# A change to a kernel

A Trainium2 kernel in Tile. Each change is traced through the code before it is run; then its result is given, and at the end why.

## The inputs

From the reference program:

~~~python
D_MODEL = 1024
BATCH = 1
SEQ = 1024
DEPTH = 1
CTX_LEN = 256
GRID_W = 64
ROPE_THETA = 10000.0
NORM_EPS = 1e-6
Q_BLOCK = 128
A_HEADS = 4
A_HEAD_DIM = 64
A_WIDTH = A_HEADS * 2 * A_HEAD_DIM
B_HEADS = 8
B_NOPE = 64
B_ROPE = 32
B_VDIM = 64
B_Q_RANK = 256
B_KV_RANK = 128
B_WIDTH = B_HEADS * B_VDIM
MIX_WIDTH = A_WIDTH + B_WIDTH
IN_WIDTH = 3 * A_WIDTH + B_Q_RANK + B_KV_RANK + B_ROPE
SPLIT_POINTS = (A_WIDTH, 2 * A_WIDTH, 3 * A_WIDTH, 3 * A_WIDTH + B_Q_RANK,
                3 * A_WIDTH + B_Q_RANK + B_KV_RANK)
FFN_HIDDEN = -(-8 * D_MODEL // (3 * 256)) * 256
kernel_name = "hybrid_diffattn_mla_dit_layer"
_drawn_inputs = setup_inputs
def setup_inputs(seed: int = 0) -> dict:
    key = jax.random.key(seed)
    ks = jax.random.split(key, 17)
    f32 = jnp.float32
    def nrm(k, shape, scale):
        return jax.random.normal(k, shape, f32) * scale
    return {
        "x": nrm(ks[0], (BATCH, SEQ, D_MODEL), 1.0),
        "c": nrm(ks[1], (BATCH, D_MODEL), 1.0),
        "ctx": nrm(ks[2], (BATCH, CTX_LEN, D_MODEL), 1.0),
        "c_ctx": nrm(ks[3], (D_MODEL,), 1.0),
        "w_ada": nrm(ks[4], (DEPTH, D_MODEL, 6 * D_MODEL), 0.5 * D_MODEL ** -0.5),
        "b_ada": nrm(ks[5], (DEPTH, 6 * D_MODEL), 0.01),
        "w_in": nrm(ks[6], (DEPTH, D_MODEL, IN_WIDTH), D_MODEL ** -0.5),
        "q_a_norm": 1.0 + nrm(ks[7], (DEPTH, B_Q_RANK), 0.05),
        "kv_a_norm": 1.0 + nrm(ks[8], (DEPTH, B_KV_RANK), 0.05),
        "w_q_up": nrm(ks[9], (DEPTH, B_Q_RANK, B_HEADS * (B_NOPE + B_ROPE)), B_Q_RANK ** -0.5),
        "w_kv_up": nrm(ks[10], (DEPTH, B_KV_RANK, B_HEADS * (B_NOPE + B_VDIM)), B_KV_RANK ** -0.5),
        "diff_lambda": nrm(ks[11], (DEPTH, 4, A_HEAD_DIM), 0.1),
        "diff_subln": 1.0 + nrm(ks[12], (DEPTH, 2 * A_HEAD_DIM), 0.05),
        "w_out": nrm(ks[13], (DEPTH, MIX_WIDTH, D_MODEL), MIX_WIDTH ** -0.5),
        "w_ffn_in": nrm(ks[14], (DEPTH, D_MODEL, 2 * FFN_HIDDEN), D_MODEL ** -0.5),
        "w_ffn_out": nrm(ks[15], (DEPTH, FFN_HIDDEN, D_MODEL), FFN_HIDDEN ** -0.5),
        "final_norm": 1.0 + nrm(ks[16], (D_MODEL,), 0.05),
    }
def setup_inputs(seed=0):
    import zlib
    import numpy as np
    out = dict(_drawn_inputs(seed))
    spreads = {}
    factors = {'b_ada': 4.618,
     'q_a_norm': 8.0,
     'kv_a_norm': 8.0,
     'w_q_up': 2.994,
     'diff_lambda': 5.509,
     'diff_subln': 6.459}
    for name, (base, spread) in spreads.items():
        noise = np.random.default_rng([zlib.crc32(name.encode()), seed]).standard_normal(out[name].shape)
        drawn = base * np.exp(spread * noise) if base else spread * noise
        out[name] = __import__('jax').numpy.asarray(drawn.astype(out[name].dtype))
    for name, factor in factors.items():
        out[name] = (out[name] * factor).astype(out[name].dtype)
    return out
~~~

## The kernel

This version passes the check below. Parts that the changes do not touch are left out, as marked.

~~~python
from contextlib import ExitStack
import numpy as np
import concourse.bass as bass
import concourse.tile as tile
from concourse import mybir
from concourse.masks import make_identity
from concourse._compat import with_exitstack
F32 = mybir.dt.float32
F32R = mybir.dt.float32r
AF = mybir.ActivationFunctionType
ALU = mybir.AluOpType
AX = mybir.AxisListType
PSUM = bass.MemoryType.PSUM
DRAM = bass.MemoryType.DRAM
P = 128
D = 1024
KD = D // P
NL = 1024
NC = 256
NT = NL + NC
HA = 4
HB = 8
QRANK = 256
# ... lines 24 to 30 stand in the diff
EPS = 1e-6
LAM_INIT = 0.2
SCALE_A = 64 ** -0.5
SCALE_B = 96 ** -0.5
SLICES = ((0, 512), (512, 512), (1024, 256))
class Op:
    def __init__(self, engine, time, deps, prio, name, args):
        self.engine, self.time, self.prio, self.name, self.args = engine, time, prio, name, args
        self.deps = [d for d in deps if d is not None]
def schedule(ops, near=0.0):
    for i, o in enumerate(ops):
        o.index, o.left, o.users = i, len(o.deps), []
        for d in o.deps:
            d.users.append(o)
    free, ready = {}, {}
    def put(o):
        at = max((d.end + (0.06 if d.engine == o.engine else 0.22) for d in o.deps), default=0.0)
        ready.setdefault(o.engine, []).append((at, o))
    for o in ops:
        if not o.left:
            put(o)
    while True:
        best = None
        for engine, waiting in ready.items():
            if waiting:
                f = free.get(engine, 0.0)
                soon = max(f, min(at for at, _ in waiting)) + near
                at, o = min((w for w in waiting if w[0] <= soon), key=lambda w: (w[1].prio, w[1].index))
                if best is None or max(f, at) < best[0]:
                    best = max(f, at), at, o
        if best is None:
            return max(o.end for o in ops)
        start, at, o = best
# ... lines 64 to 70 left out
PRIO = {'mod': 60.0, 'sum_mod': 0.0, 'TA': 4.8, 'TB': 7.5, 'lagA': 1.5, 'lagB': 0.0, 'near': 0.1, 'Alatent0': 0, 'Acontext': 1, 'Alatent1': 1.5, 'Amax_latent0': 1, 'Amax_context': 1.5, 'Amax_latent1': 2.5, 'Aexp0': 2.5, 'Aexp1': 4, 'Atranspose': 0, 'Ahigh': 0.5, 'Alow': 1, 'Asum': 2, 'Blatent0': 0, 'Bcontext': 1, 'Blatent1': 1.5, 'Bmax_latent0': 1, 'Bmax_context': 1.5, 'Bmax_latent1': 2.5, 'Bexp0': 2.5, 'Bexp1': 4, 'Btranspose': 0, 'Bhigh': 0.5, 'Blow': 1, 'Bsum': 2, 'factor': 6, 'weigh': 6, 'combine': 6, 'inverse': 6, 'normalise': 6, 'square': 0, 'diagonal': 0, 'load': 0, 'out': 0}
def attention_graph(prio=PRIO):
    ops = []
    base = [0.0]
    def op(engine, time, deps, name, *args, kind=None, late=0.0):
        o = Op(engine, time, deps, base[0] + late + prio[kind or name], name, args)
        ops.append(o)
        return o
    slots, order = {}, {}
    def slot(tag, bufs):
        got = slots.setdefault(tag, [])
        return got[-bufs] if len(got) >= bufs else None
# ... lines 83 to 85 left out
    T = []
    scored = {}
    loads, evac, stats, spreads = {}, {}, [], []
    def after(tag, o):
        if tag in order:
            o.deps.append(order[tag])
        order[tag] = o
        return o
    def block(n, A):
        nonlocal x
        u, qh, b, j = n
# ... lines 97 to 99 left out
        first = op("PE", 0.86 * w, need + [x[0]], "latent", n, 0, kind=k + "latent0")
        ctx_ = op("PE", 0.43 * w, need + x, "context", n, kind=k + "context")
        second = op("PE", 0.86 * w, need + [x[1]], "latent", n, 1, kind=k + "latent1")
        mc = op("DVE", 0.6, [ctx_], "max_context", n, kind=k + "max_context")
        m0 = op("DVE", 1.13, [first], "max_latent", n, 0, kind=k + "max_latent0")
# ... lines 105 to 109 left out
        for i, l in enumerate((l0, l1)):
            x.append(after("exp", op("ACT", 1.3, [l, slot(*tags[i])], "exp", n, i, kind=k + f"exp{i}")))
            slots[tags[i][0]].append(None)
        scored[u, qh, j] = (first, second, ctx_)
# ... lines 114 to 120 left out
        for i in range(2):
            f = op("DVE", 0.08, [x[i]], "inverse", n, i)
            done.append(op("Pool", 1.31, [f], "normalise", n, i))
        return done
    def chunk(c, ready, A):
        nonlocal acc_free
        k = "A" if A else "B"
        kc = c[3]
        t = after("T", op("PE", 0.436, ready + (T[-2] if len(T) > 1 else []), "transpose", c, kind=k + "transpose"))
# ... lines 130 to 132 left out
        T.append([h, l])
        sh = op("PE", 0.43 if A else 0.215, [h, acc_free if kc == 0 else None] + low_sum[-1:], "sum_high", c, kind=k + "sum")
        low_sum.append(op("PE", 0.215, [l, sh], "sum_low", c, kind=k + "sum"))
        return t
    def finish(u, qh, j, A):
        nonlocal acc_free
        if A:
            acc_free = op("ACT", 0.478, low_sum[-1:], "evac_a", u, qh, kind="Ahigh")
            evac[u, qh] = acc_free
        else:
            a = op("ACT", 0.478, low_sum[-1:] + evac.get("cat", []), "evac_b", u, qh, j, kind="Bhigh")
            acc_free = op("DVE", 0.602, [a], "add_b", u, qh, j, kind="Blow")
            h = op("ACT", 0.52, [acc_free], "cat_high", u, qh, j, kind="Bhigh", late=5.0)
            evac["cat"] = [h, op("DVE", 0.6, [h], "cat_low", u, qh, j, kind="Blow", late=5.0)]
    def stat(h, qh):
        sq = op("Pool", 1.23, [evac[h, qh]] + [s[0] for s in stats[-1:]], "square", h, qh)
        s = after("T", op("PE", 0.43, [sq] + T[-2], "sums", h, qh, kind="square"))
        c = op("DVE", 0.15, [s], "keep_sums", h, qh, kind="square")
        T.append([c])
        stats.append((s, c))
    def spread(h, qh, root):
        d = op("Pool", 1.4, [root] + spreads[-1:], "diagonal", h, qh)
        s = after("T", op("PE", 0.86, [d] + T[-2], "spread", h, qh, kind="diagonal"))
        a = op("DVE", 0.66, [s], "apply", h, qh, kind="diagonal")
        T.append([a])
        spreads.append(s)
    units = [(u, qh, 0) for u in range(HA) for qh in range(2)]
    units += [(u, qh, j) for u in range(HA, 8) for qh in range(2) for j in range(2)]
    added, mods = [], {}
    rows = [(v, k) for v in (2, 3) for k in range(KD)]
    def modulation():
        v, k = rows.pop(0)
        ld = op("DMA", 4.0, [added[-2] if len(added) > 1 else None, x[1]], "load_mod", v, k, kind="load")
# ... lines 166 to 169 left out
        added.append(o)
        mods[v] = o
    def sum_mod(v):
        s = after("T", op("PE", 1.75, [mods[v]] + T[-2], "sum_mod", v, kind="sum_mod"))
        T.append([op("DVE", 0.1, [s], "keep_mod", v, kind="sum_mod")])
    vt_last, t, root = {}, 0.0, None
    for i, (u, qh, j) in enumerate(units):
        A = u < HA
        per = prio["TA"] * 4 if A else prio["TB"] * 2
        base[0] = t
        if j == 0:
            if qh == 0:
                loads[u] = op("DMA", 9.0 if u else 0.0, list(scored.get((u - 2, 1, 0 if u - 2 < HA else 1), ())) + [vt_last.get(u - 2)],
                              "load_kv", u, kind="load")
            loads[u, qh] = op("DMA", 5.0 if u + qh else 0.0, [o for jj in range(2) for o in scored.get((u - 1, qh, jj), ())],
                              "load_q", u, qh, kind="load")
        if not A:
            loads[u, qh, j] = op("DMA", 2.0, scored.get((u - 1 + qh, 1 - qh, j), ()) if u - 1 + qh >= HA else (),
                                 "load_rope", u, qh, j, kind="load")
        ready = []
        for b in range(4 if A else 2):
            base[0] = t + b * (prio["TA"] if A else prio["TB"])
            ready += block((u, qh, b, j), A)
        t += per
        lag = prio["lagA"] * prio["TA"] if A else prio["lagB"] * prio["TB"]
# ... lines 195 to 202 stand in the diff
                m = op("DVE", 0.3, [stats[-1][1]], "mean", kind="square")
                r = op("ACT", 2.8, [m], "root", kind="square")
                root = op("DVE", 0.3, [r], "inverse_root", kind="square")
            if root and kc in (2, 7) and len(spreads) < 8:
                spread(len(spreads) // 2, len(spreads) % 2, root)
        for tag in ("e1", "e"):
            slots[tag] = [o or last for o in slots.get(tag, ())]
        vt_last[u] = low_sum[-1]
        finish(u, qh, j, A)
        for _ in range((1, 1, 1, 2)[i % 4] if not A else 0):
# ... lines 213 to 225 stand in the diff
    ctx: ExitStack,
    tc: tile.TileContext,
    xT: bass.AP,
    cc: bass.AP,
    w_ada: bass.AP,
    vecs: bass.AP,
    w_in: bass.AP,
    w_q_up: bass.AP,
    w_kv_up: bass.AP,
    diff_lambda: bass.AP,
    w_out: bass.AP,
    w_ffn_in: bass.AP,
    w_ffn_out: bass.AP,
    ropeA: bass.AP,
    ropeB: bass.AP,
    outT: bass.AP,
):
    nc = tc.nc
    ACT, DVE, POOL, PE = nc.scalar, nc.vector, nc.gpsimd, nc.tensor
    dma = nc.sync.dma_start
    def pool(stack, name, side=None, space=None, bufs=1):
        kw = {}
        if side:
            kw["side"] = side
        if space is not None:
            kw["space"] = space
        if space is not DRAM:
            kw["reuse_waits"] = "tile"
        return stack.enter_context(tc.tile_pool(name=name, bufs=bufs, **kw))
    def f32(ap):
        return ap.bitcast(F32)
    def split(hi, lo, src, scale=None, act_hi=True, lo_eng=None):
        if scale is None:
            if act_hi:
                ACT.activation(hi, src, AF.Copy)
            else:
                DVE.tensor_copy(hi, src)
            (lo_eng or DVE).tensor_tensor(lo, src, f32(hi), ALU.subtract)
        else:
            ACT.activation(hi, src, AF.Copy, scale=scale)
            DVE.scalar_tensor_tensor(lo, src, scale, f32(hi), ALU.mult, ALU.subtract)
    const = pool(ctx, "const")
    ring = pool(ctx, "ring")
    dram = pool(ctx, "dram", space=DRAM)
    ident = const.tile([P, P], F32, name="ident")
    make_identity(nc, ident)
    ones = const.tile([P, P], F32, name="ones")
    POOL.memset(ones, 1.0)
    eps = const.tile([P, 1], F32, name="eps")
    POOL.memset(eps, EPS)
    modA = const.tile([P, 16, 2], F32, name="modA")
    modF = const.tile([P, 32], F32, name="modF")
    scF = const.tile([P, 8], F32, name="scF")
# ... lines 279 to 282 left out
    fnorm = const.tile([P, 8], F32, name="fnorm")
# ... lines 284 to 286 left out
    QA = [dram.tile([2, 2, 64, NL], F32, name=f"QA{h}") for h in range(HA)]
    KA = [dram.tile([2, 2, 64, NT], F32, name=f"KA{h}") for h in range(HA)]
    VA = [dram.tile([10, P, 256], F32, name=f"VA{h}") for h in range(HA)]
    QB = [dram.tile([2, 2, 64, NL], F32, name=f"QB{h}") for h in range(HB // 2)]
    QRD = dram.tile([HB, 2, 32, NL], F32, name="QRD")
# ... lines 292 to 294 left out
    def fetch_w(src, width, kk=8):
        wf = ring.tile([P, 8, P], F32, tag="wf", name="wf", bufs=2)
        wh = ring.tile([P, 8, P], F32R, tag="wh", name="wh", bufs=3)
        wl = ring.tile([P, 8, P], F32R, tag="wl", name="wl", bufs=3)
        wf, wh, wl = (t[:, :kk, :width] for t in (wf, wh, wl))
        dma(wf, src)
        return wh, wl, wf
    def load_w(src, width, kk=8):
        wh, wl, wf = fetch_w(src, width, kk)
        split(wh, wl, wf)
        return wh, wl
    def mm3(ps, wh, wl, xh, xl, kk, start=True, stop=True):
        n = 3 * kk
        i = 0
        for k in range(kk):
            for a, b in ((wh, xh), (wh, xl), (wl, xh)):
                PE.matmul(ps, a(k), b(k), start=start and i == 0, stop=stop and i == n - 1)
                i += 1
    def column_sums(ps, sq, n, first=True, last=True):
        for t in range(n // P):
            PE.matmul(ps[:, 2 * t:2 * t + 2], sq[:, t * P:(t + 1) * P], ones[:, 0:2], start=first, stop=last)
    def inverse_rms(rs, ps, count):
        ACT.activation(rs, ps.rearrange("p (t j) -> p t j", j=2)[:, :, 0], AF.Sqrt, bias=eps, scale=1.0 / count)
        DVE.reciprocal(rs, rs)
    def spread(ps, rs, dg, n, eng):
        for t in range(n // P):
            eng.tensor_scalar(dg[:, t * P:(t + 1) * P], ident, rs[:, t:t + 1], 1.0, ALU.mult, ALU.mult)
        PE.matmul(ps[:, :n], ones, dg[:, :n], start=True, stop=True)
# ... lines 323 to 327 left out
    hH = hpool.tile([P, KD, NT], F32R, name="hH")
    hL = hpool.tile([P, KD, NT], F32R, name="hL")
    mmp = pool(p2, "mm", space=PSUM)
    def mm_tile():
        return mmp.tile([P, 512], F32, tag="mm", name="mm", bufs=8)
# ... lines 333 to 337 left out
    dma(ct, cc.rearrange("(c p) -> c p", p=P))
    x = sp.tile([P, KD, NT], F32, name="x")
    lpr = f32(sp.tile([P, 2, KD, P], F32R, tag="wah", name="lpr", bufs=2)).rearrange("p a b c -> p (a b c)")
# ... lines 341 to 343 left out
    for k in range(KD):
        dma(x[:, k, :], xT[k * P:(k + 1) * P, :])
        if k == 1:
            dma(smalls, vecs.rearrange("(c p) -> c p", p=P))
            dma(lp, diff_lambda.rearrange("a b -> (a b)").partition_broadcast(P))
    def load_ada(k):
        was = []
        for i in range(2):
            was.append(sp.tile([P, KD, P], F32, tag="wa", name="wa", bufs=3))
            dma(was[i], w_ada.rearrange("(r p) c -> p r c", p=P)[:, :, i * D + k * P:i * D + (k + 1) * P])
        return was
    def ada_tiles():
        return [sp.tile([P, 2, KD, P], F32R, tag=tag, name=tag, bufs=2) for tag in ("wah", "wal")]
    def split_ada(wa, eng, eng2=None, between=None):
# ... lines 358 to 360 left out
        for i in range(2):
            if i and between:
                between()
            (i and eng2 or eng).tensor_tensor(wal[:, i], wa[i], f32(wah[:, i]), ALU.subtract)
# ... lines 365 to 367 left out
    st.enter_context(tc.manual_schedule(engines=ENGINES))
    was = [load_ada(0)]
    mixw = [fetch_w(mix_cols(i), P) for i in range(2)]
    was.append(load_ada(1))
    wkr = sp.tile([P, KD, 32], F32, name="wkr")
    dma(wkr, win_cols(1920, 32))
    was.append(load_ada(2))
    ACT.activation(ct, ct, AF.Silu)
    ctp = mm_tile()
    PE.transpose(ctp[:, 0:16], ct, ident[0:16, 0:16])
    DVE.tensor_copy(cT, ctp[:, 0:16])
    c4 = sp.tile([P, KD, 4], F32R, name="c4")
    cv = cT.rearrange("p (j r) -> p r j", j=2)
    split(c4[:, :, 0:2], c4[:, :, 2:4], cv, act_hi=False)
    sel = sp.tile([4, 2], F32, name="sel")
    for i in range(2):
        DVE.tensor_tensor(sel[:, i:i + 1], ident[0:4, i:i + 1], ident[0:4, i + 2:i + 3], ALU.add)
    def ada_part(w, i):
        for r in range(KD):
            PE.matmul(adp[0:4, 0:256], c4[:, r, :], w[i][:, :, r, :], start=r == 0 and i == 0, stop=r == KD - 1 and i == 1)
# ... lines 388 to 391 left out
    def ada_columns(k, row):
        for i in range(2):
            PE.matmul(adp[:, 256 + 2 * i:258 + 2 * i], row[:, i * P:(i + 1) * P], sel, start=True, stop=True)
        for i in range(2):
            DVE.tensor_scalar(modA[:, 8 * i + k, :], adp[:, 256 + 2 * i:258 + 2 * i], bT[:, 8 * i + k:8 * i + k + 1],
                              float(i), ALU.add, ALU.add)
    def modulate(k):
        for j, (t0, n) in ((0, (0, 512)), (0, (512, 512)), (1, (1024, 256))):
            sl = slice(t0, t0 + n)
            sh, sc, t = modA[:, k, j:j + 1], modA[:, 8 + k, j:j + 1], x[:, k, sl]
            DVE.scalar_tensor_tensor(t, t, sc, rstd[:, sl], ALU.mult, ALU.mult)
            ACT.activation(hH[:, k, sl], t, AF.Identity, bias=sh)
        for j, (t0, n) in ((0, (0, 1024)), (1, (1024, 256))):
            sl = slice(t0, t0 + n)
            DVE.scalar_tensor_tensor(hL[:, k, sl], x[:, k, sl], modA[:, k, j:j + 1], f32(hH[:, k, sl]),
                                     ALU.add, ALU.subtract)
# ... lines 408 to 410 left out
    acc = dg = room[:, 0:NT]
    sqs = room[:, NT:NT + 640], lpr[:, 640:1280]
    halves = slice(0, 640), slice(640, NT)
    for k in range(KD):
        for sq, sl in zip(sqs, halves):
            sq = sq if k else acc[:, sl]
# ... lines 417 to 450 left out
    for i, (t0, n) in enumerate(SLICES):
        rb = mm_tile()
# ... lines 453 to 467 left out
    def group(k, part):
        for ps, (b, i) in zip(lows, low):
# ... lines 470 to 493 left out
    p2.enter_context(tc.manual_schedule(engines={mybir.EngineType.PE}))
# ... lines 495 to 498 left out
        ps = mm_tile()[:m, :n]
# ... lines 500 to 505 left out
    def rope(ps, m, t0, n, cos, sin, mask):
        t1, sh = stage("t1")[:m, :n], stage("sh")[:m, :n]
# ... lines 508 to 513 left out
    def spill(src, m, n, dst_hi, dst_lo, scale=None):
# ... lines 515 to 540 left out
        ps = mm_tile()
# ... lines 542 to 560 left out
    for j, (ps, (b, i)) in enumerate(zip(lows, low)):
# ... lines 562 to 564 left out
        sqs[b, i] = (bp.tile([P, 512], F32, tag=tag, name="sq", bufs=1) if tag else stage("sh"))[:, :n]
# ... lines 566 to 570 left out
        ps = mm_tile()
# ... lines 572 to 580 left out
    def up_weights():
        for k in range(2):
            wf = ring.tile([P, 8, P], F32, tag="wf", name="wf", bufs=2).rearrange("p a b -> p (a b)")[:, 0:768]
            dma(wf, w_q_up[k * P:(k + 1) * P, :])
            split(wqH[:, k, :], wqL[:, k, :], wf)
        wf = ring.tile([P, 8, P], F32, tag="wf", name="wf", bufs=2).rearrange("p a b -> p (a b)")
# ... lines 587 to 592 left out
        t0, n = SLICES[i]
# ... lines 594 to 608 left out
                l = bp.tile([P, 512], F32R, tag=f"nl{b}", name="nl", bufs=1)[:, :n]
# ... lines 610 to 612 left out
    def up_tasks(i):
        t0, n = SLICES[i]
        tsl = slice(t0, t0 + n)
        cn, kn = [], []
        got = [low_norm(i, (0,), kvgain, kn)]
# ... lines 618 to 647 left out
        ks = [lambda b=b: kn_(b) for b in range(4)] + [lambda t=t: vn(t) for t in range(n // P)]
        got.append(None)
        while ks or qs:
            got += ks[:2] + qs[:1]
            ks, qs = ks[2:], qs[1:]
# ... lines 653 to 656 left out
    ahead = []
# ... lines 658 to 661 left out
    for i, (t0, n) in enumerate(SLICES):
        ps = mm_tile()[:64, :n]
# ... lines 664 to 695 left out
        for i, (t0, n) in enumerate(SLICES):
# ... lines 697 to 718 left out
    def load_q(u, qh):
        qt = (at if qh else at0).tile([P, 2, 2, 512], F32R, tag="qt", name="qt", bufs=1)
        sl = slice(qh * 512, qh * 512 + 512)
# ... lines 722 to 768 left out
    lps = pool(pS, "lps", space=PSUM)
    at = pool(p3b, "att")
    S = lps.tile([P, 2 * NT], F32, name="S")
# ... lines 772 to 780 left out
    class Attention:
        def __init__(self):
            self.kv, self.qd, self.e, self.s, self.T, self.ph, self.pl, self.acc = kv, qd, {}, {}, {}, {}, {}, {}
            self.qr, self.wo, self.wm, self.mod = {}, {}, {}, {}
            self.p3e = ExitStack()
            self.epool = pool(self.p3e, "epool")
            self.ms = at.tile([P, HA * 8], F32, name="ms")
            self.KR = at.tile([P, NT], F32R, name="KRt")
            for s in range(2):
                dma(f32(self.KR[64 * s:64 * s + 64, :]), KRD.rearrange("s f t -> (s f) t"))
# ... lines 791 to 800 left out
        def load_rope(self, u, qh, j):
            qr = at.tile([P, 512], F32R, tag="qr", name="qr", bufs=2)
            for s in range(4):
                dma(f32(qr[32 * s:32 * s + 32, :]), QRD[2 * (u - HA) + j, s // 2, :, qh * 512:qh * 512 + 512])
            self.qr[u, qh, j] = qr
        def jobs(self, n):
# ... lines 807 to 809 left out
            if u < HA:
                cs = slice(b * P, (b + 1) * P)
                return [[(qt[:, i, s, cs], kt[:, i, :]) for s in range(2)] for i in range(2)]
            got = []
            for i in range(2):
                cs = slice((2 * b + i) * P, (2 * b + i + 1) * P)
                got.append([(qt[:, j, s, cs], kt[:, j, :]) for s in range(2)] + [(self.qr[u, qh, j][:, cs], self.KR)])
            return got
        def scores(self, n, i, segs, banks):
            job = self.jobs(n)[i]
            for seg in segs:
                c0, k0, w = SEG[i][seg]
                for s, (q, k) in enumerate(job):
                    m = PE.matmul(S[:, c0:c0 + w], q, k[:, k0:k0 + w], start=s == 0, stop=s == len(job) - 1)
                    on_banks(m, banks, PE)
# ... lines 825 to 829 left out
        def max_context(self, n):
            sl = S[:, NL:NL + 512].rearrange("p (j c) -> p j c", j=2)
            on_banks(DVE.tensor_reduce(self.stats(n)[1], sl, AX.X, ALU.max, negate=True), {2}, DVE)
        def max_latent(self, n, i):
            sl = S[:, i * (NT + 256):i * (NT + 256) + NL]
            on_banks(DVE.tensor_reduce(self.stats(n)[0][:, i:i + 1], sl, AX.X, ALU.max, negate=True), BANKS[i], DVE)
# ... lines 836 to 838 left out
        def exp(self, n, i):
# ... lines 840 to 850 left out
            m = ACT.activation(e, S[:, i * NT:(i + 1) * NT], AF.Exp, bias=self.s[n][0][:, i:i + 1], accum_out=total)
            on_banks(m, {2} | BANKS[i], ACT)
        def factor(self, n):
            u, qh, b, j = n
            l1, l2 = l1st[:, u * 8 + qh * 4 + b:u * 8 + qh * 4 + b + 1], self.s[n][2][:, 1:2]
            DVE.reciprocal(l2, l2)
            DVE.scalar_tensor_tensor(l2, l2, l1, nlam, ALU.mult, ALU.mult)
        def weigh(self, n):
            POOL.tensor_scalar(self.e[n, 1], self.e[n, 1], self.s[n][2][:, 1:2], 1.0, ALU.mult, ALU.mult)
        def combine(self, n):
            POOL.tensor_tensor(self.e[n, 0], self.e[n, 0], self.e[n, 1], ALU.add)
        def inverse(self, n, i):
            DVE.reciprocal(self.s[n][2][:, i:i + 1], self.s[n][2][:, i:i + 1])
        def normalise(self, n, i):
            POOL.tensor_scalar(self.e[n, i], self.e[n, i], self.s[n][2][:, i:i + 1], 1.0, ALU.mult, ALU.mult)
        def transpose(self, c):
            u, qh, j, kc = c
            self.T[c] = lps.tile([P, 512], F32, tag="T", name="T", bufs=2)
            for b in range(4):
                e = self.e[(u, qh, b, 0), 0] if u < HA else self.e[(u, qh, b // 2, j), b % 2]
                PE.transpose(self.T[c][:, b * P:(b + 1) * P], e[:, kc * P:(kc + 1) * P], ident)
        def high(self, c):
            self.ph[c] = at.tile([P, 512], F32R, tag="ph", name="ph", bufs=3)
            ACT.activation(self.ph[c], self.T[c], AF.Copy)
        def low(self, c):
            self.pl[c] = at.tile([P, 512], F32R, tag="pl", name="pl", bufs=3)
            DVE.tensor_tensor(self.pl[c], self.T[c], f32(self.ph[c]), ALU.subtract)
        def sum_high(self, c):
            u, qh, j, kc = c
            if kc == 0:
                self.acc[u, qh, j] = lps.tile([P, 512], F32, tag="acc", name="acc", bufs=1)
            vt = self.kv[u][1]
            vs = (slice(0, P), slice(P, 2 * P)) if u < HA else (slice(j * P, (j + 1) * P),)
            for i, v in enumerate(vs):
                PE.matmul(self.acc[u, qh, j], vt[:, kc, v], self.ph[c], start=kc == 0 and i == 0, stop=False)
        def sum_low(self, c):
            u, qh, j, kc = c
            v = slice(j * P, (j + 1) * P) if u >= HA else slice(0, P)
            PE.matmul(self.acc[u, qh, j], self.kv[u][1][:, kc, v], self.pl[c], start=False, stop=kc == 9)
        def evac_a(self, u, qh):
            ACT.activation(oT[:, u, qh * 512:qh * 512 + 512], self.acc[u, qh, 0], AF.Copy)
        def halves(self, u, j):
            return slice(64 * j, 64 * j + 64), slice(64 - 64 * j, 128 - 64 * j)
        def evac_b(self, u, qh, j):
            mine, other = self.halves(u, j)
            self.o = at.tile([P, 512], F32, tag="otmp", name="otmp", bufs=1)
            ACT.activation(self.o[mine, :], self.acc[u, qh, j][other, :], AF.Copy)
        def add_b(self, u, qh, j):
            mine, other = self.halves(u, j)
            DVE.tensor_tensor(self.o[mine, :], self.acc[u, qh, j][mine, :], self.o[mine, :], ALU.add)
# ... lines 901 to 904 left out
        def cat_low(self, u, qh, j):
            DVE.tensor_tensor(self.cat(u, qh, j, 1), self.o[self.halves(u, j)[0], :],
                              f32(self.cat(u, qh, j, 0)), ALU.subtract)
        def square(self, h, qh):
            o = oT[:, h, qh * 512:qh * 512 + 512]
            self.sq = at.tile([P, 512], F32, tag="sq", name="sq", bufs=1)
            POOL.tensor_tensor(self.sq, o, o, ALU.mult)
        def sums(self, h, qh):
            self.T["s"] = lps.tile([P, 512], F32, tag="T", name="T", bufs=2)
            column_sums(self.T["s"], self.sq, 512)
        def keep_sums(self, h, qh):
            DVE.tensor_copy(self.ms[:, h * 8 + qh * 4:h * 8 + qh * 4 + 4],
                            self.T["s"][:, 0:8].rearrange("p (t j) -> p t j", j=2)[:, :, 0])
        def mean(self):
            DVE.scalar_tensor_tensor(l1st, l1st, EPS * P, l1st, ALU.mult, ALU.mult)
            DVE.tensor_tensor(self.ms, self.ms, l1st, ALU.add)
        def root(self):
            ACT.activation(self.ms, self.ms, AF.Sqrt, scale=1.0 / P)
        def inverse_root(self):
            DVE.reciprocal(self.ms, self.ms)
        def diagonal(self, h, qh):
            self.dg = at.tile([P, 512], F32, tag="sq", name="dg", bufs=1)
            for t in range(4):
                r = self.ms[:, h * 8 + qh * 4 + t:h * 8 + qh * 4 + t + 1]
                POOL.tensor_scalar(self.dg[:, t * P:(t + 1) * P], ident, r, 1.0, ALU.mult, ALU.mult)
        def spread(self, h, qh):
            self.T["s"] = lps.tile([P, 512], F32, tag="T", name="T", bufs=2)
            PE.matmul(self.T["s"], ones, self.dg, start=True, stop=True)
        def apply(self, h, qh):
            o = oT[:, h, qh * 512:qh * 512 + 512]
            DVE.scalar_tensor_tensor(o, o, subln, self.T["s"], ALU.mult, ALU.mult)
        def load_mod(self, v, k):
            self.wm[v, k] = ring.tile([P, 8, P], F32, tag="wf", name="wm", bufs=2).rearrange("p a b -> p (a b)")
            dma(self.wm[v, k], w_ada[k * P:(k + 1) * P, (2 + v) * D:(3 + v) * D])
        def weigh_mod(self, v, k, half):
            sl = slice(half * 512, half * 512 + 512)
            if v not in self.mod:
                tag = ("wh", "wl")[v % 2]
                self.mod[v] = f32(ring.tile([P, 8, P], F32R, tag=tag, name="mod", bufs=3)).rearrange("p a b -> p (a b)")
            to = self.wm[v, k] if k else self.mod[v]
            POOL.tensor_scalar(to[:, sl], self.wm[v, k][:, sl], cT[:, k:k + 1], 1.0, ALU.mult, ALU.mult)
        def add_mod(self, v, k, half):
            sl = slice(half * 512, half * 512 + 512)
            POOL.tensor_tensor(self.mod[v][:, sl], self.mod[v][:, sl], self.wm[v, k][:, sl], ALU.add)
        def sum_mod(self, v):
            self.T["m"] = lps.tile([P, 512], F32, tag="T", name="T", bufs=2)
            column_sums(self.T["m"], self.mod[v], D)
        def keep_mod(self, v):
            DVE.tensor_tensor(modF[:, 8 * v:8 * v + 8], self.T["m"][:, 0:16].rearrange("p (t j) -> p t j", j=2)[:, :, 0],
                              bT[:, 16 + 8 * v:24 + 8 * v], ALU.add)
        def fetch_out(self, d):
            self.wo[d] = fetch_w(w_out.rearrange("(k p) c -> p k c", p=P)[:, :, d * P:(d + 1) * P], P)
        def high_out(self, d):
            ACT.activation(self.wo[d][0], self.wo[d][2], AF.Copy)
        def low_out(self, d):
            DVE.tensor_tensor(self.wo[d][1], self.wo[d][2], f32(self.wo[d][0]), ALU.subtract)
        def project(self, d):
            for k in range(4):
                for i, (a, b) in enumerate(((0, 0), (0, 1), (1, 0))):
                    m = PE.matmul(S[:, d * 512:d * 512 + 512], self.wo[d][a][:, k + 4, :], catB[0][:, k, b, 0:512],
                                  start=k == 0 and i == 0, stop=False)
                    on_banks(m, {d}, PE)
    def load_out(d):
        return load_w(w_out.rearrange("(k p) c -> p k c", p=P)[:, :, d * P:(d + 1) * P], P)
    catB = []
    em = Attention()
    ops = attention_graph()
    schedule(ops, PRIO["near"])
    ops.sort(key=lambda o: o.start)
    last_a = max(i for i, o in enumerate(ops) if o.name in ("exp", "combine", "transpose") and o.args[0][0] < HA)
    with tc.manual_schedule(engines=ENGINES):
        for i, o in enumerate(ops):
            getattr(em, o.name)(*o.args)
            if i == last_a:
                em.p3e.close()
                catB.append(pool(p3, "catb", side="right").tile([P, 4, 2, NL], F32R, name="catB"))
# ... lines 981 to 986 stand in the diff
    h2[0] = [keep.tile([P, KD, 512], F32R, name=f"h2{s}") for s in "ab"]
# ... lines 988 to 1028 stand in the diff
        sl = slice(qh * 512, qh * 512 + 512)
        xr = op.tile([P, 512], F32, tag="xr", name="xr", bufs=3)
        dma(xr, xT[d * P:(d + 1) * P, sl])
# ... lines 1032 to 1110 stand in the diff
    tok = np.arange(NL)
    cos, sin = np.empty((dim, NL), np.float32), np.empty((dim, NL), np.float32)
    for d in range(dim):
        pos = (tok // GRID_W if d < half else tok % GRID_W).astype(np.float32)
        ang = pos * inv[d % quarter].astype(np.float32)
        cos[d] = np.cos(ang)
        sin[d] = np.sin(ang) * (-1.0 if d % half < quarter else 1.0)
    return np.stack([np.tile(cos, (reps, 1)), np.tile(sin, (reps, 1))])
def kernel(**inputs):
    import concourse.bacc as _bacc
    from concourse.bass_utils import run_bass_kernel_spmd as _run
    a = {k: np.asarray(v) for k, v in inputs.items()}
    wq = a["w_q_up"][0].reshape(QRANK, HB, 96)
    wkv = a["w_kv_up"][0].reshape(KVRANK, HB, 128)
    lay = [
        ("xT", np.concatenate([a["x"][0].T, a["ctx"][0].T], axis=1)),
        ("cc", np.concatenate([a["c"][0], a["c_ctx"]])),
        ("w_ada", a["w_ada"][0]),
        ("vecs", np.concatenate([a["q_a_norm"][0], a["kv_a_norm"][0], a["diff_subln"][0], a["final_norm"],
                                 a["b_ada"][0]])),
        ("w_in", a["w_in"][0]),
        ("w_q_up", np.concatenate([wq[:, :, :64].reshape(QRANK, 512), wq[:, :, 64:].reshape(QRANK, 256)], axis=1)),
# ... lines 1133 to 1135 left out
        ("w_ffn_in", a["w_ffn_in"][0].reshape(KD, P, 2, NJ, P).transpose(3, 2, 1, 0, 4)),
        ("w_ffn_out", a["w_ffn_out"][0]),
# ... lines 1138 to 1142 left out
    for name, v in lay:
        v = np.ascontiguousarray(v)
        arrays[f"in_{name}_dram"] = v
        args.append(nc.dram_tensor(f"in_{name}_dram", v.shape, mybir.dt.from_np(v.dtype), kind="ExternalInput").ap())
    args.append(nc.dram_tensor("out_0_dram", (D, NL), F32, kind="ExternalOutput").ap())
# ... lines 1148 to 1150 left out
    return np.ascontiguousarray(r.results[0]["out_0_dram"].T)[None]
~~~

## The check

Each version is built for the chip and then run in the instruction-level simulator with its race detector on. The run must end, and the outputs must be finite and agree with the reference within bounds. A version can fail by a data race, a semaphore race, a deadlock, NaN or inf, wrong values, a read of memory that it has not written, or a refusal by the build. The simulator fills memory that was never written with NaN and refuses most reads of bytes that still belong to an earlier tile. Tile gives a tile its slot at its first write; tiles of one tag take their slots in the order in which the code first writes them, while other ready work may be reordered; a deadlock over slots is found when the kernel is built. The race detector takes semaphore waits and drains, with what follows from them, as order. Queue order serves between TensorE's matmuls and transposes, except in the row-tile case below; on another engine it does not order a compute instruction's write after an earlier compute instruction's read, whatever the distance. It also counts as data races, when nothing orders them, two engines on one PSUM bank and 32-partition quadrant, reads included; two matmuls from different row tiles of one tiling mode into one bank and quadrant; and two Pool instructions in which different Q7 cores both read or both write the same 16 partitions, the cores being counted from each operand's start partition. A wait on an engine's compute instruction covers its earlier compute instructions. Most reads of SBUF or PSUM bytes last written under another tensor's name are refused, padding included.

## Change 1, to the kernel above

~~~diff
--- before.py
+++ after.py
@@ -24,7 +24,7 @@
 KVRANK = 128
 HID = 2816
 FIRST = 2
-SUM_MOD = (7, 0, 1)
+SUM_MOD = (7, 0, 1), (7, 1, 0)
 NJ = HID // P
 GRID_W = 64
 ENGINES = {mybir.EngineType.PE, mybir.EngineType.Activation, mybir.EngineType.DVE, mybir.EngineType.Pool}
@@ -195,8 +195,9 @@
         for kc in range(10):
             base[0] = t + lag + kc * per / 10
             last = chunk((u, qh, j, kc), ready, A)
-            if kc == 4 and (u, qh, j) == SUM_MOD:
-                sum_mod(2)
+            if kc == 4 and (u, qh, j) in SUM_MOD:
+                sum_mod(2 + SUM_MOD.index((u, qh, j)))
+                summed = T[-1][0]
             if kc == 4 and i and units[i - 1][0] < HA:
                 stat(*units[i - 1][:2])
             if kc == 6 and u == HA and j == 1 and qh == 0:
@@ -213,13 +214,14 @@
             if rows:
                 modulation()
     base[0] = t
-    sum_mod(3)
     base[0] = t - 10.0
-    for d in range(FIRST):
-        f = op("DMA", 3.0, [vt_last[6], added[d - 2], T[-1][0] if d else None], "fetch_out", d, kind="load")
+    fetched = added[-2:]
+    for d in range(FIRST + 1):
+        f = op("DMA", 3.0, [vt_last[6], fetched[d], summed if d > 1 else None], "fetch_out", d, kind="load")
         h = op("ACT", 0.95, [f], "high_out", d, kind="out")
-        l = op("DVE", 1.15, [h], "low_out", d, kind="out")
-        op("PE", 2.6, [h, l, x[0]], "project", d, kind="out")
+        fetched.append(op("DVE", 1.15, [h], "low_out", d, kind="out"))
+        if d < FIRST:
+            op("PE", 2.6, [fetched[-1], x[0]], "project", d, kind="out")
     return ops
 @with_exitstack
 def tile_hybrid_diffattn_mla_dit_layer(
@@ -981,6 +983,7 @@
     catB = catB[0]
     DVE.tensor_scalar(scF, modF[:, 16:24], 1.0, None, ALU.add)
     p3b.close()
+    ctx.enter_context(tc.manual_schedule(engines={mybir.EngineType.PE}))
     keep = pool(ctx, "keep")
     nl = keep.tile([P, KD, NL], F32, name="nl")
     h2 = [None, None]
@@ -988,41 +991,52 @@
     tmp = pool(ctx, "tmp")
     def tmp_tile(tag, bufs=2):
         return tmp.tile([P, 512], F32, tag=tag, name=tag, bufs=bufs)
-    def stat(qh, scale):
+    sums = {}
+    def square(d, t0, n):
+        sq = tmp_tile("sq")[:, :n]
+        if d == 0:
+            sums[t0] = [tmp_tile("acc")[:, :n], None]
+            ACT.activation(sums[t0][0], nl[:, d, t0:t0 + n], AF.Square)
+            return
+        ACT.activation(sq, nl[:, d, t0:t0 + n], AF.Square)
+        if d < KD - 1:
+            POOL.tensor_tensor(sums[t0][0], sums[t0][0], sq, ALU.add)
+        else:
+            sums[t0][1] = sq
+    def stat(t0, n, eng):
+        ps = mm_tile()
+        for t in range(n // P):
+            for i, sq in enumerate(sums[t0]):
+                PE.matmul(ps[:, 2 * t:2 * t + 2], sq[:, t * P:(t + 1) * P], ones[:, 0:2], start=i == 0, stop=i == 1)
+        rs = tmp.tile([P, 4], F32, tag="rs", name="rs", bufs=2)[:, :n // P]
+        inverse_rms(rs, ps[:, 0:2 * (n // P)], D)
+        dg = tmp_tile("dg", 1)[:, :n]
+        for t in range(n // P):
+            eng.tensor_scalar(dg[:, t * P:(t + 1) * P], ident, rs[:, t:t + 1], 1.0, ALU.mult, ALU.mult)
+        return dg
+    def spread_stat(dg, n):
+        rb = mm_tile()[:, :n]
+        PE.matmul(rb, ones, dg, start=True, stop=True)
+        return rb
+    def norm2(qh, dg):
         sl = slice(qh * 512, qh * 512 + 512)
-        acc = tmp_tile("acc", 1)
+        rb = spread_stat(dg, 512)
         for k in range(KD):
-            if k == 0:
-                ACT.activation(acc, nl[:, 0, sl], AF.Square)
-            else:
-                sq = tmp_tile("sq")
-                ACT.activation(sq, nl[:, k, sl], AF.Square)
-                POOL.tensor_tensor(acc, acc, sq, ALU.add)
-        ps = mm_tile()
-        PE.matmul(ps, ones, acc, start=True, stop=True)
-        rs = tmp_tile("rs", 1)
-        ACT.activation(rs, ps, AF.Sqrt, bias=eps, scale=1.0 / D)
-        DVE.reciprocal(rs, rs)
-        return rs
-    def norm2(qh):
-        sl = slice(qh * 512, qh * 512 + 512)
-        rs = stat(qh, None)
-        for k in range(KD):
-            y = tmp_tile("y")
-            DVE.scalar_tensor_tensor(y, nl[:, k, sl], scF[:, k:k + 1], rs, ALU.mult, ALU.mult)
-            DVE.tensor_scalar(y, y, modF[:, 8 + k:9 + k], None, ALU.add)
-            split(h2[qh][0][:, k, :], h2[qh][1][:, k, :], y)
+            y, sh = tmp_tile("y"), modF[:, 8 + k:9 + k]
+            DVE.scalar_tensor_tensor(y, nl[:, k, sl], scF[:, k:k + 1], rb, ALU.mult, ALU.mult)
+            ACT.activation(h2[qh][0][:, k, :], y, AF.Identity, bias=sh)
+            DVE.scalar_tensor_tensor(h2[qh][1][:, k, :], y, sh, f32(h2[qh][0][:, k, :]), ALU.add, ALU.subtract)
     st = ExitStack()
     op = pool(st, "outp", side="right")
     catA = [op.tile([P, HA, 2, 512], F32R, name=f"catA{i}") for i in range(2)]
     for qh in range(2):
         for h in range(HA):
             split(catA[qh][:, h, 0, :], catA[qh][:, h, 1, :], oT[:, h, qh * 512:qh * 512 + 512])
-    def project(qh, d, ps, w, ks, first, banks=None):
+    def project(qh, d, ps, w, ks, banks=None):
         for k in ks:
             for i, (a, b) in enumerate(((0, 0), (0, 1), (1, 0))):
                 c = catB[:, k, b, qh * 512:qh * 512 + 512] if k < 4 else catA[qh][:, k - 4, b, :]
-                m = PE.matmul(ps, w[a][:, (k + 4) % 8, :], c, start=first and k == 0 and i == 0, stop=k == 7 and i == 2)
+                m = PE.matmul(ps, w[a][:, (k + 4) % 8, :], c, start=k == 0 and i == 0, stop=k == 7 and i == 2)
                 if banks:
                     on_banks(m, banks, PE)
     def residual(qh, d, ps, banks=None):
@@ -1032,79 +1046,133 @@
         m = DVE.scalar_tensor_tensor(nl[:, d, sl], ps, modF[:, d:d + 1], xr, ALU.mult, ALU.add)
         if banks:
             on_banks(m, banks, DVE)
-    w = load_out(FIRST)
-    ps = lps.tile([P, 512], F32, tag="T", name="T", bufs=2)
-    project(0, FIRST, ps, w, range(8), True)
-    residual(0, FIRST, ps)
-    for d in range(FIRST):
-        ps = S[:, d * 512:d * 512 + 512]
-        project(0, d, ps, em.wo[d], range(4, 8), False, {d})
-        residual(0, d, ps, {d})
+        square(d, qh * 512, 512)
+    places = {d: (S[:, d * 512:d * 512 + 512], {d}) for d in range(FIRST)}
+    def place(i):
+        if i % 5 < 3:
+            tag = ("T", "T", "acc")[i % 5]
+            return lps.tile([P, 512], F32, tag=tag, name="ps", bufs=2 if tag == "T" else 1), None
+        b = i % 5 + FIRST - 3
+        return S[:, b * 512:b * 512 + 512], {b}
+    places[FIRST] = place(0)
+    project(0, FIRST, places[FIRST][0], em.wo[FIRST], range(4))
+    for d in range(FIRST + 1):
+        ps, banks = places[d]
+        project(0, d, ps, em.wo[d], range(4, 8), banks)
+        residual(0, d, ps, banks)
     for d in range(FIRST + 1, KD):
-        i = d - FIRST - 1
-        w = load_out(d)
-        if i % 5 < 2:
-            ps, banks = lps.tile([P, 512], F32, tag=("T", "acc")[i % 2], name="ps", bufs=(2, 1)[i % 2]), None
-        else:
-            ps, banks = S[:, i * 512:i * 512 + 512], {i}
-        project(0, d, ps, w, range(8), True, banks)
+        ps, banks = place(d - FIRST)
+        project(0, d, ps, load_out(d), range(8), banks)
         residual(0, d, ps, banks)
     pS.close()
     mmp = pool(ctx, "mm2", space=PSUM)
     def mm_tile():
         return mmp.tile([P, 512], F32, tag="mm", name="mm", bufs=8)
-    norm2(0)
     for d in range(KD):
         ps = mm_tile()
-        project(1, d, ps, load_out(d), range(8), True)
+        project(1, d, ps, load_out(d), range(8))
         residual(1, d, ps)
+        if d == 0:
+            dg = stat(0, 512, DVE)
+        if d == 1:
+            norm2(0, dg)
     st.close()
     p3.close()
     keep2 = pool(ctx, "keep2")
     h2[1] = [keep2.tile([P, KD, 512], F32R, name=f"h2{s}") for s in "cd"]
-    norm2(1)
     ff = pool(ctx, "ff", side="right")
-    def ffn_in(j):
-        hh = ff.tile([P, NL], F32R, tag="hh", name="hh", bufs=3)
-        hl = ff.tile([P, NL], F32R, tag="hl", name="hl", bufs=3)
-        wg = load_w(w_ffn_in[j, 0], P)
-        wu = load_w(w_ffn_in[j, 1], P)
-        for qh in range(2):
+    class Hidden:
+        def __init__(self, j, spare=False):
+            self.j = j
+            self.hh = ff.tile([P, NL], F32R, tag="hh", name="hh", bufs=3)
+            self.hl = ff.tile([P, NL], F32R, tag="hl", name="hl", bufs=3)
+            self.wg = load_w(w_ffn_in[j, 0], P)
+            if spare:
+                wh, wl = (ff.tile([P, 8, P], F32R, tag=t, name=t, bufs=3) for t in ("oh", "ol"))
+                wf = ring.tile([P, 8, P], F32, tag="wf", name="wf", bufs=2)
+                dma(wf, w_ffn_in[j, 1])
+                split(wh, wl, wf)
+                self.wu = wh, wl
+            else:
+                self.wu = load_w(w_ffn_in[j, 1], P)
+        def into(self, qh, between=None, then=None):
             sl = slice(qh * 512, qh * 512 + 512)
             a, b = h2[qh]
             pg, pu = mm_tile(), mm_tile()
-            for ps, w in ((pg, wg), (pu, wu)):
+            for ps, w in ((pg, self.wg), (pu, self.wu)):
                 mm3(ps, lambda k: w[0][:, k, :], lambda k: w[1][:, k, :],
                     lambda k: a[:, k, :], lambda k: b[:, k, :], KD)
+                if between and ps is pg:
+                    got = between()
+            if then:
+                then(got)
             sg = tmp_tile("sq")
             ACT.activation(sg, pg, AF.Silu)
             hd = tmp_tile("y")
             DVE.tensor_tensor(hd, pu, sg, ALU.mult)
-            split(hh[:, sl], hl[:, sl], hd)
-        wf = ff.tile([P, D], F32, tag="wof", name="wof", bufs=1)
-        oh = ff.tile([P, D], F32R, tag="oh", name="oh", bufs=3)
-        ol = ff.tile([P, D], F32R, tag="ol", name="ol", bufs=3)
-        dma(wf, w_ffn_out[j * P:(j + 1) * P, :])
-        split(oh, ol, wf)
-        return hh, hl, oh, ol
-    def ffn_out(group, qh, d):
-        sl = slice(qh * 512, qh * 512 + 512)
-        ps = mm_tile()
-        mm3(ps, lambda k: group[k][2][:, d * P:(d + 1) * P], lambda k: group[k][3][:, d * P:(d + 1) * P],
-            lambda k: group[k][0][:, sl], lambda k: group[k][1][:, sl], len(group))
+            split(self.hh[:, sl], self.hl[:, sl], hd)
+        def out_weights(self):
+            wf = ff.tile([P, D], F32, tag="wof", name="wof", bufs=1)
+            self.oh, self.ol = (ff.tile([P, 8, P], F32R, tag=t, name=t, bufs=3).rearrange("p a b -> p (a b)")
+                                for t in ("oh", "ol"))
+            dma(wf, w_ffn_out[self.j * P:(self.j + 1) * P, :])
+            split(self.oh, self.ol, wf)
+    def ffn_out(group, d, t0, n):
+        sl = slice(t0, t0 + n)
+        ps = mm_tile()[:, :n]
+        mm3(ps, lambda k: group[k].oh[:, d * P:(d + 1) * P], lambda k: group[k].ol[:, d * P:(d + 1) * P],
+            lambda k: group[k].hh[:, sl], lambda k: group[k].hl[:, sl], len(group))
         DVE.scalar_tensor_tensor(nl[:, d, sl], ps, modF[:, 24 + d:25 + d], nl[:, d, sl], ALU.mult, ALU.add)
-    for g in range(NJ // 2):
-        group = [ffn_in(2 * g), ffn_in(2 * g + 1)]
+    def final(d, t0, n, rb):
+        y = nl[:, d, t0:t0 + n]
+        DVE.scalar_tensor_tensor(y, y, fnorm[:, d:d + 1], rb, ALU.mult, ALU.mult)
+        dma(outT[d * P:(d + 1) * P, t0:t0 + n], y)
+    for g in range(NJ // 2 - 1):
+        group = [Hidden(2 * g)]
+        if g == 0:
+            group[0].into(0, lambda: stat(512, 512, DVE), lambda dg: norm2(1, dg))
+            group.append(Hidden(1, spare=True))
+            group[1].into(0)
+            group[0].into(1)
+            group[1].into(1)
+            for c in group:
+                c.out_weights()
+        else:
+            for qh in range(2):
+                group[0].into(qh)
+            group[0].out_weights()
+            group.append(Hidden(2 * g + 1))
+            for qh in range(2):
+                group[1].into(qh)
+            group[1].out_weights()
         for qh in range(2):
             for d in range(KD):
-                ffn_out(group, qh, d)
-            if g == NJ // 2 - 1:
-                sl = slice(qh * 512, qh * 512 + 512)
-                rs = stat(qh, None)
-                for d in range(KD):
-                    y = tmp_tile("y")
-                    DVE.scalar_tensor_tensor(y, nl[:, d, sl], fnorm[:, d:d + 1], rs, ALU.mult, ALU.mult)
-                    dma(outT[d * P:(d + 1) * P, sl], y)
+                ffn_out(group, d, qh * 512, 512)
+    def last_out(group, t0, n, between={}):
+        for d in range(KD):
+            ffn_out(group, d, t0, n)
+            square(d, t0, n)
+            if d in between:
+                between[d]()
+    def finish(ds, t0, n, rb):
+        for d in ds:
+            final(d, t0, n, rb)
+    group = []
+    for j in range(NJ - 2, NJ):
+        group.append(Hidden(j))
+        group[-1].into(0)
+        group[-1].out_weights()
+    last_out(group, 0, 512)
+    group[0].into(1, lambda: stat(0, 512, DVE), lambda dg: finish(range(KD), 0, 512, spread_stat(dg, 512)))
+    group[1].into(1)
+    last_out(group, 512, 256)
+    got = []
+    last_out(group, 768, 256, {1: lambda: got.append(stat(512, 256, DVE)), 4: lambda: got.append(spread_stat(got[0], 256)),
+                               5: lambda: finish(range(0, 3), 512, 256, got[1]),
+                               6: lambda: finish(range(3, 6), 512, 256, got[1])})
+    dg = stat(768, 256, DVE)
+    finish(range(6, KD), 512, 256, got[1])
+    finish(range(KD), 768, 256, spread_stat(dg, 256))
 def _rope_tables(dim, reps):
     half, quarter = dim // 2, dim // 4
     inv = np.float32(10000.0) ** (-np.arange(quarter, dtype=np.float32) / np.float32(quarter))
~~~

### Trace

1. Hunks in order.
 - `SUM_MOD` becomes two tuples, so `sum_mod(3)` moves from the end of the graph to unit (7,1,0), kc 4.
 - The graph tail fetches and splits three output weights, d = 0, 1, 2 (tags wf, wh, wl).
 - A PE manual schedule is entered on `ctx` after `p3b.close()`.
 - `stat`/`norm2` become `square`, `stat`, `spread_stat`, `norm2` (tmp tags sq, acc, dg, rs, y; PSUM tag mm).
 - `place` distributes PSUM over T, T, acc and S banks 2 and 3.
 - Statistics interleave with projection.
 - `ffn_in` becomes class `Hidden` (ff tags hh, hl, oh, ol, wof; ring tags wf, wh, wl).
 - The last pair is handled separately, with token ranges (0,512), (512,256) and (768,256).

2. Does `mods[3]` exist at unit (7,1,0)? B units are i = 8..23, and `(1, 1, 1, 2)[i % 4]` pops five rows per four units: 5 after i=11, 10 after i=15, 15 after i=19, 16 after i=20. Unit (7,1,0) is i=22, so all 16 rows are in. `sum_mod(2)` runs at i=21. `self.T["m"]` is rebound by the second call, but each T operation depends on `T[-2]` and ten chunks lie between, so `keep_mod(2)` is emitted first.

3. Ring slots for d = 0, 1, 2. `fetched = added[-2:]` gives d=0 and d=1 the last two adds, and `fetched[2]` is `low_out(0)`, which frees the wf slot for d=2. Tag wh holds mod 2, wo0, wo1, and wo2 then needs mod 2's slot. Tag wl does the same with mod 3. `summed` is `keep_mod(3)`, and `fetch_out(2)` depends on it. That ordering holds. `project` depends on `low_out(d)`, which depends on `high_out(d)`.

4. Out projection. d=2 starts with `range(4)` on a T tile, `start=k == 0 and i == 0`, then continues with `range(4, 8)` and stops at k=7. d=0 and d=1 were started in `Attention.project` on banks 0 and 1 and never restart. `place(1)` is T, `place(2)` acc, `place(3)` bank 3+2-3 = 2, `place(4)` bank 3, `place(5)` T, which waits for `residual(0, 2)`, earlier in the code. Weights wo0, wo1, wo2 fill the three wh slots; `load_out(3)` needs wo0, whose last read precedes it. The body of `on_banks` is left out; its arguments match the slices.

5. New statistics. `stat` writes pairs of columns 2t:2t+2, start at i=0 and accumulate at i=1, one group completed before the next. The Trainium skill, on PSUM, says `first_mm` clears bits over the bank but not data, so finished columns keep their values. `inverse_rms` reads [P, n/128] into `rs` of the same shape. `ones` times the diagonal gives rs per token. `norm2` has `rb` as its only PSUM input, legal on VectorE. hi = y + sh, lo = (y + sh) - hi. Values agree with the old form.

6. tmp slots. acc (2): t0=0, t0=512, then 0, 512, 768; each third is preceded by the `stat` that frees the slot. sq (2): the d=7 square stays live until `stat`. In the final pass, the square of (512,256) is live while d=1 of (768,256) takes the other slot; `stat(512, 256, DVE)` then frees it. dg (1) is always spread before the next `stat`. The `sq` allocated at d=0 is never written and takes no slot.

7. Space grows by one 2 KiB acc tile and small rs tiles (dg replaces the old rs). The visible sum in the out projection is ring 32, keep 64, oT 16, catB 32, tmp 14, outp 38 = 196 KiB plus constants; the total cannot be fully formed with left-out lines.

8. First FFN pair (g=0). `fetch_w` gives wh and wl `bufs=3`. `Hidden(0)` takes wg0, wu0. `Hidden(1, spare=True)` takes wg1 from the ring and places wu1 in ff tags oh/ol. The PE order is group[0].into(0), group[1].into(0), group[0].into(1), group[1].into(1): three ring tiles live, three slots. oh: the spare is last read before both `out_weights`, so three suffice. `norm2(1)` writes `h2[1]` before any `into(1)`.

9. Middle pairs, g = 1..9. `Hidden(2g)` does into(0) and into(1) before `Hidden(2g + 1)` is made. wg and wu of the first are read for the last time there; the second's wg takes the third slot and its wu a freed one. No blocked slot.

10. Last pair, NJ = 22, j = 20, 21. The code runs `group.append(Hidden(j))`, `group[-1].into(0)`, `group[-1].out_weights()` for both, then `last_out(group, 0, 512)`, and only then `group[0].into(1, ...)` and `group[1].into(1)`. Are four weights live? For j=20: wg20, wu20 occupy two wh and two wl slots, read by into(0) and again by `group[0].into(1)`. For j=21 `Hidden(j)` uses the default `spare=False`, so both `self.wg = load_w(...)` and `self.wu = load_w(...)` come from the ring. wg21 takes the third slot. wu21 is a fourth tile.

11. What could free a slot for wu21? wg20 and wu20 are released only after all accessors, including `group[0].into(1)`. wg21 is held until `group[1].into(1)`. The first write of wu21 is `ACT.activation(hi, src, AF.Copy)` in `split`, so it waits for PE matmuls of `group[0].into(1)`. PE is under `manual_schedule(engines={PE})`, so these follow `group[1].into(0)`, whose `pu` matmuls read wu21. That is a cycle: wu21 write → slot → group[0].into(1) → PE order → group[1].into(0) → wu21. `group[0].into(1)` only frees wg20; under the fixed PE order nothing breaks the cycle. The wl tag shows the same count.

12. Remaining places. In the final pass `got[1]`, a PSUM tile, is one of 8 mm slots and its readers follow in the code. hh and oh of the last pair: two live plus one spare slot. No other cycle.

13. Weighing. The statistics, PSUM placement and graph changes trace clean. The last pair needs four wh and four wl tiles in three slots each, on every schedule with PE in code order. The build's slot allocation should meet this before any simulation, as a deadlock.

Verdict before the run: it deadlocks (chance of passing: 3 in 100).

### Result

The version deadlocked.

~~~text
DeadlockException: Deadlock detected!
Tile wh_12816 (needed by I-12819, InstActivation from kernel.py::262) is waiting for a slot of tag 'wh' (without tag= or offset=, a tile's tag is its name) of pool 'ring' (bufs=3); all of that tag's slots are held by wh_12734, wh_12740, wh_12810.
If the tiles on a line above must be live at the same time, raise bufs= for their tag or give some of them another tag.
  line 1216, in kernel: with tile.TileContext(nc) as tc:
~~~

## Trying a fix

Steps 10 and 11 found this. By allocation order, `wh_12734`, `wh_12740` and `wh_12810` are wg20, wu20 and wg21, and `wh_12816` is wu21, blocked with `bufs=3` at its first write, `I-12819`. Giving wu21 the existing spare place in oh/ol breaks the cycle for wl too.

~~~diff
--- before.py
+++ after.py
@@ -1160,5 +1160,5 @@
     group = []
     for j in range(NJ - 2, NJ):
-        group.append(Hidden(j))
+        group.append(Hidden(j, spare=j == NJ - 1))
         group[-1].into(0)
         group[-1].out_weights()
~~~

With j = 21 on the spare path, wh and wl each hold wg20, wu20 and wg21 in three slots. Tag oh then holds the j = 20 output weights, the spare and the j = 21 output weights, also three, as does ol; older tiles end with pair 9's `ffn_out`. No space is added. What remains is a fault the deadlock hid, such as a race in the rewritten statistics. Chance of passing: 85 in 100.

The patched version passed the check.

The run confirms that three `wh`, `wl`, `oh` and `ol` slots suffice with the second up weight in the spare place; the patched version was not run on a chip. The patch cures the fault for the check and keeps the change's order. It ties that weight's first write to a slot freed by pair 9's `ffn_out`. The tiles named for the message's numbers remain an inference from allocation order. No other place needs mending.

## Why change 1 failed

The deciding rule is the slot rule of a tag, which the message states: tiles that must be live together cannot outnumber `bufs`. The count comes from the code, where `fetch_w` gives three. The original `ffn_in` protected these lines: it finished both halves of one j before the next j was loaded, so the matching lines needed only two weights at once for each of `wh` and `wl`.

On a chip. The build stops while the instructions are being ordered, so no program exists and nothing reaches a chip.

The trace in hindsight. The verdict before the run was right, and steps 10 and 11 decided it. Step 11 has a false side remark, "`group[0].into(1)` only frees wg20": it reads `self.wg` and `self.wu`, so it frees both j = 20 tiles. The cycle stands regardless. The slot counts of steps 8 and 9 recount correctly (three ring tiles in the first pair; in pairs g = 1 to 9 the two of one j are read for the last time before the next j is loaded). Step 4 leaned on `on_banks`, whose body is left out, and step 7 on a total that could not be completed. The patched version passed with the statistics and PSUM places as changed, and its pools fitted. No second fault showed.

To carry over. When a loop is reordered so that one half of several items runs before the other half of any, count per tag the tiles still to be read in the second half and compare with `bufs`, at every place where the new order is used, not just the one that has a spare.
